# A change to a kernel

A Trainium2 kernel in Tile. Each change is traced through the code before it is run; then its result is given, and at the end why.

## The inputs

From the reference program:

~~~python
D_MODEL = 1024
BATCH = 1
SEQ = 2048
DEPTH = 1
PLE_DIM = 256
MLA_HEADS = 4
QK_NOPE_DIM = 128
QK_ROPE_DIM = 64
QK_HEAD_DIM = QK_NOPE_DIM + QK_ROPE_DIM
V_HEAD_DIM = 128
Q_LORA_RANK = 256
KV_LORA_RANK = 128
ROPE_THETA = 10000.0
MLA_WIDTH = MLA_HEADS * V_HEAD_DIM
Q_BLOCK = 128
MLSTM_HEADS = 4
MLSTM_HEAD_DIM = 128
MLSTM_WIDTH = MLSTM_HEADS * MLSTM_HEAD_DIM
CONV_WIDTH = 4
CHUNK = 64
D_MIX = MLA_WIDTH + MLSTM_WIDTH
IN_SIZES = (Q_LORA_RANK, KV_LORA_RANK, QK_ROPE_DIM, MLSTM_WIDTH, MLSTM_WIDTH, MLSTM_WIDTH, MLSTM_WIDTH, MLSTM_HEADS, MLSTM_HEADS)
D_IN = sum(IN_SIZES)
D_FF = ((8 * D_MODEL + 3 * 256 - 1) // (3 * 256)) * 256
EPS = 1e-6
kernel_name = "hymba_mla_mlstm_layer"
_drawn_inputs = setup_inputs
def setup_inputs(seed: int = 0) -> dict:
    key = jax.random.key(seed)
    ks = jax.random.split(key, 26)
    f32 = jnp.float32
    def nrm(k, shape, scale):
        return jax.random.normal(k, shape, f32) * scale
    def gain(k, shape):
        return 1.0 + 0.05 * jax.random.normal(k, shape, f32)
    L = DEPTH
    x = nrm(ks[0], (BATCH, SEQ, D_MODEL), 1.0)
    p = nrm(ks[1], (DEPTH, BATCH, SEQ, PLE_DIM), 1.0)
    offset = jax.random.randint(ks[2], (BATCH, 1), 0, 1024, dtype=jnp.int32)
    positions = (offset + jnp.arange(SEQ, dtype=jnp.int32)[None, :]).astype(jnp.int32)
    return {
        "x": x,
        "p": p,
        "positions": positions,
        "attn_pre_norm": gain(ks[3], (L, D_MODEL)),
        "attn_post_norm": gain(ks[4], (L, D_MODEL)),
        "w_in": nrm(ks[5], (L, D_MODEL, D_IN), D_MODEL ** -0.5),
        "q_norm": gain(ks[6], (L, Q_LORA_RANK)),
        "kv_norm": gain(ks[7], (L, KV_LORA_RANK)),
        "w_uq": nrm(ks[8], (L, Q_LORA_RANK, MLA_HEADS * QK_HEAD_DIM), Q_LORA_RANK ** -0.5),
        "w_ukv": nrm(ks[9], (L, KV_LORA_RANK, MLA_HEADS * (QK_NOPE_DIM + V_HEAD_DIM)), KV_LORA_RANK ** -0.5),
        "conv_w": nrm(ks[10], (L, CONV_WIDTH, 2 * MLSTM_WIDTH), CONV_WIDTH ** -0.5),
        "conv_b": nrm(ks[11], (L, 2 * MLSTM_WIDTH), 0.02),
        "gate_bias_i": nrm(ks[12], (L, MLSTM_HEADS), 0.1),
        "gate_bias_f": 3.0 + nrm(ks[13], (L, MLSTM_HEADS), 0.5),
        "mlstm_norm": gain(ks[14], (L, MLSTM_WIDTH)),
        "w_out": nrm(ks[15], (L, D_MIX, D_MODEL), D_MIX ** -0.5),
        "ffn_pre_norm": gain(ks[16], (L, D_MODEL)),
        "ffn_post_norm": gain(ks[17], (L, D_MODEL)),
        "w_gate": nrm(ks[18], (L, D_MODEL, D_FF), D_MODEL ** -0.5),
        "w_up": nrm(ks[19], (L, D_MODEL, D_FF), D_MODEL ** -0.5),
        "w_down": nrm(ks[20], (L, D_FF, D_MODEL), D_FF ** -0.5),
        "w_ple_proj": nrm(ks[21], (L, PLE_DIM, D_MODEL), PLE_DIM ** -0.5),
        "w_ple_gate": nrm(ks[22], (L, D_MODEL, D_MODEL), D_MODEL ** -0.5),
    }
def setup_inputs(seed=0):
    import zlib
    import numpy as np
    out = dict(_drawn_inputs(seed))
    spreads = {}
    factors = {'q_norm': 7.204,
     'kv_norm': 4.168,
     'conv_b': 28.607,
     'gate_bias_i': 200.0,
     'gate_bias_f': 30.832,
     'mlstm_norm': 8.0}
    for name, (base, spread) in spreads.items():
        noise = np.random.default_rng([zlib.crc32(name.encode()), seed]).standard_normal(out[name].shape)
        drawn = base * np.exp(spread * noise) if base else spread * noise
        out[name] = __import__('jax').numpy.asarray(drawn.astype(out[name].dtype))
    for name, factor in factors.items():
        out[name] = (out[name] * factor).astype(out[name].dtype)
    return out
~~~

## The kernel

This version passes the check below. Parts that the changes do not touch are left out, as marked.

~~~python
import math
from contextlib import ExitStack
import concourse.bass as bass
import concourse.tile as tile
from concourse import mybir
F32 = mybir.dt.float32
F32R = mybir.dt.float32r
I32 = mybir.dt.int32
AF = mybir.ActivationFunctionType
ALU = mybir.AluOpType
AX = mybir.AxisListType
PSUM = bass.MemoryType.PSUM
DRAM = bass.MemoryType.DRAM
P = 128
D = 1024
T = 2048
TB = 512
NB = T // TB
KD = D // P
# ... lines 20 to 22 left out
H = 4
# ... lines 24 to 29 left out
def two_pi_parts():
    import numpy as np
    from fractions import Fraction
    pi = Fraction("3.14159265358979323846264338327950288419716939937510582097494459")
    rest, parts = 2 * pi, []
    for _ in range(6):
        e = math.floor(math.log2(float(rest)))
        step = Fraction(2) ** (e - 10)
        part = (rest // step) * step
        parts.append(float(part))
        rest -= part
    return parts
# ... lines 42 to 48 stand in the diff
    def setup(self):
        nc, a = self.nc, self.a
        c = self.const = self.pool(self.ctx, "const")
        self.dram = self.pool(self.ctx, "dram", space=DRAM)
        def const(name, shape):
            t = c.tile(shape, F32, name=name)
            nc.scalar.dma_start(out=t, in_=a[name])
            return t
        self.vecs = const("vecs", [P, 48])
        self.ident = const("ident", [P, P])
        nc.vector.tensor_scalar(self.vecs[:, 8:10], self.vecs[:, 8:10], QK_SCALE, None, ALU.mult)
        self.convp = const("convp", [P, 40])
        self.ones = c.tile([P, P], F32, name="ones")
        nc.vector.memset(self.ones, 1.0)
        R = H * T // P
        self.cols = c.tile([P, 3, R], F32, name="g_cols")
        self.dec = c.tile([P, R], F32, name="g_dec")
        self.rmean = {}
        for n in (1024, 256, 128):
            self.rmean[n] = c.tile([P, 1], F32, name=f"rmean{n}")
# ... lines 69 to 75 stand in the diff
        self.so = [dt([H, P, 2 * TB], F32, name=f"so{i}") for i in range(2)]
        self.q_n = [dt([H, P, TB], F32, name=f"q_n{b}") for b in range(NB)]
        self.k_n = [dt([H, P, TB], F32, name=f"k_n{b}") for b in range(NB)]
        self.v_n = [dt([4, P, H * P], F32, name=f"v_n{b}") for b in range(NB)]
        self.q_r = [dt([2, P, TB], F32, name=f"q_r{b}") for b in range(NB)]
        self.k_r = [dt([64, TB], F32, name=f"k_r{b}") for b in range(NB)]
        self.mix = [dt([2 * H, P, TB], F32, name=f"mix{b}") for b in range(NB)]
        self.y1 = [dt([KD, P, TB], F32, name=f"y1_{b}") for b in range(NB)]
        self.h1 = [dt([KD, P, TB], F32, name=f"h1_{b}") for b in range(NB)]
# ... lines 85 to 91 stand in the diff
    def split(self, src, hi, lo, hi_eng="act", lo_eng="dve"):
        if hi_eng == "act":
            self.nc.scalar.copy(out=hi, in_=src)
        else:
            self.nc.vector.tensor_copy(out=hi, in_=src)
        self.tt(lo_eng, lo, src, hi.bitcast(F32), ALU.subtract)
    def mm3(self, out, w, x, start, stop):
        mm = self.nc.tensor.matmul
        mm(out, w[0], x[0], start=start, stop=False)
        mm(out, w[0], x[1], start=False, stop=False)
        mm(out, w[1], x[0], start=False, stop=stop)
    def rsqrt(self, pool, name, m, shape):
        v = self.nc.vector
        y = pool.tile(shape, F32, name=name + "_y", bufs=2)
        b = pool.tile(shape, F32, name=name + "_b", bufs=2)
        v.tensor_scalar(y.bitcast(I32), m.bitcast(I32), -0.5, MAGIC_RSQRT, ALU.mult, ALU.add)
        for _ in range(3):
            v.tensor_tensor(b, y, y, ALU.mult)
            v.scalar_tensor_tensor(b, b, -0.5, m, ALU.mult, ALU.mult)
            v.scalar_tensor_tensor(y, b, 1.5, y, ALU.add, ALU.mult)
        return y
    def rms_begin(self, pool, acc, n, name="nrm"):
        nc = self.nc
        st = self.aux()
        for j in range(4):
            nc.tensor.matmul(st[:, j:j + 1], acc[:, j * P:(j + 1) * P], self.rmean[n], start=True, stop=True)
# ... lines 118 to 142 stand in the diff
        return self.psx.tile([P, TB], F32, name="psx")
    def square_sum(self, acc, src, first, eng="pool"):
        nc, g = self.nc, self.g
        if first:
            nc.scalar.activation(out=acc, in_=src, func=AF.Square)
            return
        sq = g.tile([P, TB], F32, name="sq", bufs=self.sq_bufs)
        nc.scalar.activation(out=sq, in_=src, func=AF.Square)
        self.tt(eng, acc, acc, sq, ALU.add)
    def acc_tile(self):
        return self.g.tile([P, TB], F32, name="acc", bufs=self.acc_bufs)
    def load(self, src):
        t = self.g.tile([P, TB], F32, name="ld", bufs=self.ld_bufs)
        self.nc.sync.dma_start(out=t, in_=src)
        return t
    def x_pair(self, src, lo_eng="dve"):
        g = self.g
        hi = g.tile([P, TB], F32R, name="xh", bufs=28)
        lo = g.tile([P, TB], F32R, name="xl", bufs=28)
        self.split(src, hi, lo, "act", lo_eng)
        return hi, lo
    def w_pair(self, src, n=TB, lo_eng="dve"):
        g = self.g
        hi = g.tile([P, TB], F32R, name="wh", bufs=self.w_bufs)
        lo = g.tile([P, TB], F32R, name="wl", bufs=self.w_bufs)
        self.split(src[:, :n], hi[:, :n], lo[:, :n], "act", lo_eng)
        return hi, lo
    def w_load(self, src, n=TB):
        t = self.g.tile([P, TB], F32, name="wr", bufs=self.wr_bufs)
        self.nc.sync.dma_start(out=t[:, :n], in_=src)
        return t
    def x_ops(self, get):
        g, tt = self.g, self.tt
        ops = [[] for _ in range(7)]
# ... lines 177 to 184 stand in the diff
            ops[1].append(self.x_pair(t2, "pool"))
            ops[2].append(self.x_pair(b21, "pool"))
            tt("dve", b12, b22, b12, ALU.subtract)
            ops[3].append(self.x_pair(b12, "dve"))
            ops[4].append(self.x_pair(t1, "pool"))
            tt("dve", b21, t2, b21, ALU.subtract)
            ops[5].append(self.x_pair(b21, "dve"))
            ops[6].append(self.x_pair(b22, "pool"))
        return ops
    def w_ops(self, w1, w2):
        g, tt = self.g, self.tt
# ... lines 196 to 202 stand in the diff
        tt("dve", s2, s1, a11, ALU.subtract)
        o1 = self.w_pair(s2)
        o2 = self.w_pair(a12, lo_eng="pool")
        tt("pool", a21, a11, a21, ALU.subtract)
        o3 = self.w_pair(a21)
        o4 = self.w_pair(s1)
        o5 = self.w_pair(a22, lo_eng="pool")
        tt("dve", a12, a12, s2, ALU.subtract)
        o6 = self.w_pair(a12)
        return [o0, o1, o2, o3, o4, o5, o6]
    def strassen(self, xo, pairs, emit):
        nc, g, tt = self.nc, self.g, self.tt
        def ct():
            return g.tile([P, TB], F32, name="ct", bufs=self.ct_bufs)
        def prod(ps, w, x, kk, start, stop):
            s = slice(kk * P, (kk + 1) * P)
            self.mm3(ps, (w[0][:, s], w[1][:, s]), x[kk], start, stop)
        n = len(pairs)
        for j, (w1, w2) in enumerate(pairs):
            wo = self.w_ops(w1, w2)
            ps = [self.bank() for _ in range(7)]
            if j in (0, n - 1):
# ... lines 225 to 237 stand in the diff
            c1, u2, c2, u3, c5, c22 = (ct() for _ in range(6))
            nc.scalar.copy(out=c1, in_=p1)
            tt("dve", u2, p6, c1, ALU.add)
            nc.scalar.copy(out=c2, in_=p2)
            tt("pool", c1, c2, c1, ALU.add)
            emit(j, 0, 0, c1)
            tt("dve", u3, p7, u2, ALU.add)
            nc.scalar.copy(out=c5, in_=p5)
            tt("dve", c22, p5, u3, ALU.add)
            emit(j, 1, 1, c22)
            tt("dve", u3, u3, p4, ALU.subtract)
            emit(j, 1, 0, u3)
            tt("pool", u2, c5, u2, ALU.add)
            tt("dve", u2, p3, u2, ALU.add)
            emit(j, 0, 1, u2)
    def phase1(self):
        nc, a, V = self.nc, self.a, self.vecs
        st = ExitStack()
        with st:
            g = self.g = self.pool(st, "inp")
# ... lines 258 to 334 stand in the diff
                rot = []
                for i in range(2):
                    ps = self.bank()
                    for k in range(2):
# ... lines 339 to 345 stand in the diff
                    cs, sn = self.angles(b)
                    for z, (x, y, op) in enumerate(((0, 1, ALU.subtract), (1, 0, ALU.add))):
                        t1 = g.tile([P, TB], F32, name="ct", bufs=self.ct_bufs)
                        t2 = g.tile([P, TB], F32, name="ct", bufs=self.ct_bufs)
                        nc.vector.tensor_tensor(t1, rot[x], cs, ALU.mult)
                        nc.vector.tensor_tensor(t2, rot[y], sn, ALU.mult)
                        nc.gpsimd.tensor_tensor(t1, t1, t2, op)
                        nc.sync.dma_start(out=self.q_r[b][z], in_=t1)
                    self.rope_key(b, cs, sn)
    def angles(self, b):
        out = []
        for z in range(2):
            t = self.g.tile([P, TB], F32, name="ld", bufs=self.ld_bufs)
            for j in range(4):
                self.nc.sync.dma_start(out=t[32 * j:32 * j + 32, :], in_=self.cs[z, 32 * b:32 * b + 32, :])
            out.append(t)
        return out
    def rope_key(self, b, cs, sn):
        nc = self.nc
        tok = slice(b * TB, (b + 1) * TB)
        kc, ks = (self.g.tile([P, TB], F32, name="ld", bufs=self.ld_bufs) for _ in range(2))
        nc.sync.dma_start(out=kc[0:64], in_=self.kg[0:64, tok])
        nc.sync.dma_start(out=ks[0:32], in_=self.kg[32:64, tok])
        nc.sync.dma_start(out=ks[32:64], in_=self.kg[0:32, tok])
        nc.vector.tensor_tensor(kc[0:64], kc[0:64], cs[0:64], ALU.mult)
        nc.gpsimd.tensor_tensor(ks[0:64], ks[0:64], sn[0:64], ALU.mult)
# ... lines 372 to 410 stand in the diff
                    raws[i] = [g.tile([P, T2 + 3], F32, name="raw", bufs=2), 0]
                    raw = raws[i][0]
                    if tb == 0:
                        nc.gpsimd.memset(raw[:, 0:3], 0.0)
                    else:
                        nc.gpsimd.tensor_copy(out=raw[:, 0:3], in_=halo[:, i, :])
                raw = raws[i][0]
                nc.scalar.copy(out=raw[:, 3 + t * TB:3 + (t + 1) * TB], in_=c)
                raws[i][1] += 1
                if raws[i][1] == 2:
                    nc.gpsimd.tensor_copy(out=new_halo[:, i, :], in_=raw[:, T2:T2 + 3])
                    cw = self.convp[:, 5 * i:5 * i + 5]
                    for o in (0, TB):
                        cv = g.tile([P, TB], F32, name="cv", bufs=1)
                        nc.scalar.activation(out=cv, in_=raw[:, o:o + TB], func=AF.Identity,
                                             scale=cw[:, 0:1], bias=cw[:, 4:5])
                        for k in range(1, 4):
                            nc.vector.scalar_tensor_tensor(cv, raw[:, o + k:o + k + TB], cw[:, k:k + 1], cv,
                                                           ALU.mult, ALU.add)
                        nc.scalar.activation(out=cv, in_=cv, func=AF.Silu)
                        nc.sync.dma_start(out=self.qk[tb][i, :, o:o + TB], in_=cv)
            elif i < 16:
                nc.sync.dma_start(out=self.vT[tb][i - 12, :, t * TB:(t + 1) * TB], in_=c)
            else:
                h = i - 16
                nc.scalar.activation(out=c, in_=c, func=AF.Sigmoid)
                nc.gpsimd.tensor_tensor(c, c, V[:, 11 + h:12 + h].broadcast_to([P, TB]), ALU.mult)
# ... lines 438 to 487 stand in the diff
        with st:
            mp = self.mp = self.pool(st, "mlstm")
            self.psM = self.pool(st, "psM", bufs=2, space=PSUM)
            self.psO = self.pool(st, "psO", bufs=1, space=PSUM)
            self.psS = self.pool(st, "psS", bufs=3, space=PSUM)
            self.psT = self.pool(st, "psT", bufs=2, space=PSUM)
            self.Cst = mp.tile([P, H, 130], F32, name="Cst", bufs=2)
            nc.vector.memset(self.Cst, 0.0)
            self.mask2 = mp.tile([P, P], F32, name="mask2")
            nc.sync.dma_start(out=self.mask2, in_=a["mask_sl"])
            self.vaug = []
            for i in range(3):
                t = mp.tile([P, H, 130], F32, name=f"vaug{i}")
                nc.gpsimd.memset(t[:, :, 128:130], 1.0)
                self.vaug.append(t)
            self.attention(st)
    def gates(self):
# ... lines 505 to 507 left out
        R = H * NC
        def g(name, shape=(R, P)):
            return gp.tile(list(shape), F32, name="g_" + name, bufs=1)
        rows = []
        for _ in range(2):
            x = gp.tile([P, 4, P], F32, name="ct", bufs=self.ct_bufs)
# ... lines 514 to 516 left out
        self.rd = self.dram.tile([2, R, P], F32, name="g_rd")
        i16, f16 = rows[0:2]
        nc.sync.dma_start(out=i16, in_=self.kg[64:68].rearrange("h (c l) -> (h c) l", l=P))
        nc.sync.dma_start(out=f16, in_=self.kg[68:72].rearrange("h (c l) -> (h c) l", l=P))
        v.tensor_scalar(i16, i16, gb[:, 0:1], None, ALU.add)
        v.tensor_scalar(f16, f16, gb[:, 1:2], None, ALU.add)
        t, e = rows[2:4]
        v.scalar_tensor_tensor(t, f16, -1.0, f16, ALU.mult, ALU.max)
        act(out=e, in_=t, func=AF.Exp, scale=-1.0)
# ... lines 526 to 566 left out
    def mlstm(self, gi):
# ... lines 568 to 572 left out
        def bank():
            return self.psM.tile([P, TB], F32, name="ps_m")
# ... lines 575 to 582 left out
        for cc in range(2):
            c = 2 * gi + cc
            cs = slice(cc * P, (cc + 1) * P)
# ... lines 586 to 611 left out
            for hh in range(2):
                hs = (2 * hh, 2 * hh + 1)
                kv = bank().rearrange("p (a x) -> p a x", a=2)
# ... lines 615 to 642 left out
        for cc in range(2):
            cs = slice(cc * P, (cc + 1) * P)
# ... lines 645 to 649 left out
    def attention(self, st):
# ... lines 651 to 664 left out
        for h in range(H):
            self.kn, self.vn = [], []
            for qb in range(NB):
                self.kn.append(self.fetch(self.k_n[qb][h], "kn", 6))
                self.vn.append(self.fetch(self.v_n[qb][:, :, h * P:(h + 1) * P].rearrange("t p d -> p t d"), "vn", 6))
                if h == 0:
                    raw = ap.tile([P, TB], F32, name="araw", bufs=3)
                    for z in range(2):
                        nc.sync.dma_start(out=raw[64 * z:64 * z + 64], in_=self.k_r[qb])
                    hi, lo = (ap.tile([P, TB], F32R, name=f"kr{s}_{qb}") for s in range(2))
# ... lines 675 to 679 left out
    def fetch(self, src, name, bufs):
        ap = self.ap
        raw = ap.tile([P, TB], F32, name="araw", bufs=3)
# ... lines 683 to 686 left out
        hi = ap.tile([P, TB], F32R, name=name + "h", bufs=bufs)
        lo = ap.tile([P, TB], F32R, name=name + "l", bufs=bufs)
        self.split(raw, hi, lo, "act", "pool")
        return hi, lo
    def attend(self, h, qb):
# ... lines 692 to 695 left out
        raw = ap.tile([P, TB], F32, name="araw", bufs=3)
# ... lines 697 to 699 left out
        nc.scalar.copy(out=qr, in_=raw)
# ... lines 701 to 705 left out
        for j in range(4):
            qs = slice(j * P, (j + 1) * P)
            for c in range(nch):
                diag = c == qb
# ... lines 710 to 730 left out
        else:
            rs = ap.tile([P, 4], F32, name="rs", bufs=2)
# ... lines 733 to 739 left out
            v.tensor_tensor(fac, fac, rs.unsqueeze(2).broadcast_to([P, 4, nch]), ALU.mult)
        for c in range(nch):
            for j in range(4):
# ... lines 743 to 746 left out
                else:
                    nc.gpsimd.tensor_tensor(sl, sl, fac[:, j, c:c + 1].broadcast_to([P, w]), ALU.mult)
        o_ps = self.psO.tile([P, TB], F32, name="ps_o")
        nkt = 4 * qb + 4
        for kt in range(nkt):
            j0 = max(0, kt - 4 * qb)
            t_ps = self.psT.tile([P, TB], F32, name="ps_t")
            kc = slice((kt % 4) * P, (kt % 4 + 1) * P)
            for j in range(j0, 4):
                nc.tensor.transpose(t_ps[:, j * P:(j + 1) * P], pt[j, kt // 4][:, kc], self.ident)
            c0 = j0 * P
# ... lines 758 to 760 left out
            else:
                th = ap.tile([P, TB], F32R, name="pth", bufs=3)
                tl = ap.tile([P, TB], F32R, name="ptl", bufs=3)
                ph, pl = th[:, c0:], tl[:, c0:]
                a0, b0 = c0, 0
            nc.scalar.copy(out=ph[:, b0:], in_=t_ps[:, c0:])
            v.tensor_tensor(pl[:, b0:], t_ps[:, c0:], ph[:, b0:].bitcast(F32), ALU.subtract)
            vk = (vn[kt // 4][0][:, kc], vn[kt // 4][1][:, kc])
            self.mm3(o_ps[:, a0:], vk, (ph, pl), kt == 0, kt == nkt - 1)
        o = ap.tile([P, TB], F32, name="ao", bufs=2)
        nc.scalar.copy(out=o, in_=o_ps)
        nc.sync.dma_start(out=self.mix[qb][h], in_=o)
    def phase3(self):
        nc, a, V = self.nc, self.a, self.vecs
        st = ExitStack()
        with st:
            g = self.g = self.pool(st, "ffn")
# ... lines 778 to 784 stand in the diff
                for t in range(2):
                    accs[2 * tb + t] = self.acc_tile()
                seen = set()
                def emit(j, n, t, c):
                    b = 2 * tb + t
                    nc.sync.dma_start(out=dst[b][2 * j + n], in_=c)
                    self.square_sum(accs[b], c, b not in seen)
                    seen.add(b)
                self.strassen(xo, [(w[2 * j], w[2 * j + 1]) for j in range(nt // 2)], emit)
            acc1 = {}
            def first_norm(b, r):
                acc = self.acc_tile()
                for n in range(KD):
                    y = self.load(self.y1[b][n])
                    x = self.load(a["xT"][n, :, b * TB:(b + 1) * TB])
                    nc.vector.scalar_tensor_tensor(y, y, V[:, 16 + n:17 + n], r, ALU.mult, ALU.mult)
                    nc.vector.tensor_tensor(y, y, x, ALU.add)
                    nc.sync.dma_start(out=self.h1[b][n], in_=y)
                    self.square_sum(acc, y, n == 0)
                if b < 2:
                    self.later.append(lambda: rf.__setitem__(b, self.rms_begin(g, acc, 1024, f"rf{b}")))
                else:
                    self.rms_later(acc, 1024, lambda r: make_f(b, r))
            def make_f(b, r):
                for n in range(KD):
                    x = self.load(self.h1[b][n])
                    nc.vector.scalar_tensor_tensor(x, x, V[:, 24 + n:25 + n], r, ALU.mult, ALU.mult)
                    nc.sync.dma_start(out=self.f[b][n], in_=x)
                f_done.append(b)
            for tb in range(2):
                xo = self.x_ops(lambda k, t: self.load(self.mix[2 * tb + t][k]))
                linear(xo, a["w_out"], KD, tb, self.y1, acc1)
                for b in (2 * tb, 2 * tb + 1):
                    self.rms_later(acc1[b], 1024, lambda r, b=b: first_norm(b, r))
            for tb in range(2):
                def get(k, t):
                    b = 2 * tb + t
                    x = self.load(self.h1[b][k])
                    nc.vector.scalar_tensor_tensor(x, x, V[:, 24 + k:25 + k], r[t], ALU.mult, ALU.mult)
                    return x
# ... lines 825 to 833 left out
            for b in range(NB):
                xs = [self.x_pair(self.load(self.hf[b][k]), "pool" if k % 3 == 0 else "dve") for k in range(KF)]
                acc = self.acc_tile()
                for n in range(KD):
                    ps = self.bank()
# ... lines 839 to 847 left out
                    y = g.tile([P, TB], F32, name="ct", bufs=self.ct_bufs)
# ... lines 849 to 856 left out
    def second_norm(self, b, r):
        nc, V = self.nc, self.vecs
# ... lines 859 to 878 left out
    def embed(self, tb, xo):
        nc, a, g = self.nc, self.a, self.g
        pp = []
        for t in range(2):
            for k in range(2):
                x = self.load(a["pT"][k, :, (2 * tb + t) * TB:(2 * tb + t + 1) * TB])
                hi = g.tile([P, TB], F32R, name="acc", bufs=self.acc_bufs)
                lo = g.tile([P, TB], F32R, name="ppl", bufs=4)
# ... lines 887 to 889 left out
        def emit(j, n, t, c):
# ... lines 891 to 896 left out
            ps = self.aux()
# ... lines 898 to 904 left out
            else:
                hi, lo = xo[0][i] if i < 4 else xo[6 if t else 2][i - 4]
# ... lines 907 to 918 left out
def layout(inp):
# ... lines 920 to 931 left out
    kg = np.zeros((D, P), np.float32)
# ... lines 933 to 935 left out
    a["w_in"] = f(tiles(np.concatenate([w[:, 0:384], kg, mq, mk, mv, mo], axis=1)))
# ... lines 937 to 939 left out
    a["w_uq"] = f(tiles(np.concatenate(cols, axis=1)).transpose(1, 0, 2).reshape(P, 1536))
# ... lines 941 to 948 left out
    vecs = np.zeros((P, 48), np.float32)
# ... lines 950 to 958 left out
    a["ropec"] = f(np.tile(inv, 4)[:, None])
# ... lines 960 to 980 left out
~~~

## The check

Each version is built for the chip and then run in the instruction-level simulator with its race detector on. The run must end, and the outputs must be finite and agree with the reference within bounds. A version can fail by a data race, a semaphore race, a deadlock, NaN or inf, wrong values, a read of memory that it has not written, or a refusal by the build. The simulator fills memory that was never written with NaN and refuses most reads of bytes that still belong to an earlier tile. Tile gives a tile its slot at its first write; tiles of one tag take their slots in the order in which the code first writes them, while other ready work may be reordered; a deadlock over slots is found when the kernel is built.

## Change 1, to the kernel above

~~~diff
--- before.py
+++ after.py
@@ -42,7 +42,7 @@
 class Layer:
     def __init__(self, ctx, tc, a):
         self.ctx, self.tc, self.nc, self.a = ctx, tc, tc.nc, a
-        self.later = []
+        self.later, self.side = [], []
     def pool(self, stack, name, bufs=1, space=None):
         kw = {} if space is None else {"space": space}
         return stack.enter_context(self.tc.tile_pool(name=name, bufs=bufs, **kw))
@@ -69,7 +69,6 @@
             nc.vector.memset(self.rmean[n], 1.0 / n)
         dt = self.dram.tile
         self.lat_raw = [dt([3, P, TB], F32, name=f"lat_raw{b}") for b in range(NB)]
-        self.lat = [dt([3, P, TB], F32, name=f"lat{b}") for b in range(NB)]
         self.kg = dt([72, T], F32, name="kg")
         self.qk = [dt([8, P, 2 * TB], F32, name=f"qk{i}") for i in range(2)]
         self.vT = [dt([H, P, 2 * TB], F32, name=f"vT{i}") for i in range(2)]
@@ -85,7 +84,6 @@
         self.hf = [dt([KF, P, TB], F32, name=f"hf{b}") for b in range(NB)]
         self.y2 = [dt([KD, P, TB], F32, name=f"y2_{b}") for b in range(NB)]
         self.f = [dt([KD, P, TB], F32, name=f"f{b}") for b in range(NB)]
-        self.u = [dt([KD, P, TB], F32, name=f"u{b}") for b in range(2)]
         self.h2 = [dt([KD, P, TB], F32, name=f"h2_{b}") for b in range(NB)]
     def tt(self, eng, out, x, y, op):
         (self.nc.gpsimd if eng == "pool" else self.nc.vector).tensor_tensor(out=out, in0=x, in1=y, op=op)
@@ -118,25 +116,35 @@
         m = pool.tile([P, 4], F32, name=name + "_m", bufs=2)
         nc.vector.tensor_scalar(m, st[:, 0:4], EPS, None, ALU.add)
         return self.rsqrt(pool, name, m, [P, 4])
-    def rms_end(self, pool, y):
+    def rms_diag(self, pool, y):
+        dg = pool.tile([P, 4, P], F32, name="tt", bufs=self.tt_bufs)
+        self.nc.vector.tensor_tensor(dg, self.ident.unsqueeze(1).broadcast_to([P, 4, P]),
+                                     y.unsqueeze(2).broadcast_to([P, 4, P]), ALU.mult)
+        return dg
+    def rms_end(self, pool, y, dg=None):
         nc = self.nc
+        if dg is None:
+            dg = self.rms_diag(pool, y)
         rb = self.aux()
-        for j in range(4):
-            dg = pool.tile([P, P], F32, name="nrm_dg", bufs=1)
-            nc.vector.tensor_scalar(dg, self.ident, y[:, j:j + 1], None, ALU.mult)
-            nc.tensor.matmul(rb[:, j * P:(j + 1) * P], self.ones, dg, start=True, stop=True)
+        nc.tensor.matmul(rb, self.ones, dg.rearrange("p a b -> p (a b)"), start=True, stop=True)
         r = pool.tile([P, TB], F32, name="nrm_r", bufs=2)
         nc.scalar.copy(out=r, in_=rb)
         return r
     def rms_later(self, acc, n, then):
         def begin():
             y = self.rms_begin(self.g, acc, n)
-            self.later.append(lambda: then(self.rms_end(self.g, y)))
+            def diag():
+                dg = self.rms_diag(self.g, y)
+                self.later.append(lambda: then(self.rms_end(self.g, y, dg)))
+            self.later.append(diag)
         self.later.append(begin)
     def run_later(self):
         todo, self.later = self.later, []
         for f in todo:
             f()
+    def tick(self):
+        if self.side:
+            self.side.pop(0)()
     def bank(self):
         return self.ps.tile([P, TB], F32, name="ps")
     def aux(self):
@@ -177,8 +185,8 @@
         for kk in range(4):
             b11, b12 = get(kk, 0), get(kk, 1)
             b21, b22 = get(4 + kk, 0), get(4 + kk, 1)
-            t1 = g.tile([P, TB], F32, name="tt", bufs=2)
-            t2 = g.tile([P, TB], F32, name="tt", bufs=2)
+            t1 = g.tile([P, TB], F32, name="tt", bufs=self.tt_bufs)
+            t2 = g.tile([P, TB], F32, name="tt", bufs=self.tt_bufs)
             ops[0].append(self.x_pair(b11, "pool"))
             tt("dve", t1, b12, b11, ALU.subtract)
             tt("dve", t2, b22, t1, ALU.subtract)
@@ -196,7 +204,7 @@
         a11, a12 = self.w_load(w1[:, 0:512]), self.w_load(w1[:, 512:1024])
         a21, a22 = self.w_load(w2[:, 0:512]), self.w_load(w2[:, 512:1024])
         def tmp():
-            return g.tile([P, TB], F32, name="st", bufs=2)
+            return g.tile([P, TB], F32, name="tt", bufs=self.tt_bufs)
         s1, s2 = tmp(), tmp()
         tt("pool", s1, a21, a22, ALU.add)
         o0 = self.w_pair(a11, lo_eng="pool")
@@ -225,13 +233,16 @@
                 for kk in range(4):
                     for i in range(7):
                         prod(ps[i], wo[i], xo[i], kk, kk == 0, kk == 3)
-                    if kk == 1:
+                        if i in (2, 5):
+                            self.tick()
+                    if kk in (0, 2):
                         self.run_later()
             else:
                 for i in range(7):
                     for kk in range(4):
                         prod(ps[i], wo[i], xo[i], kk, kk == 0, kk == 3)
-                    if i == 3:
+                    self.tick()
+                    if i in (1, 3, 5):
                         self.run_later()
             self.run_later()
             p1, p6, p2, p7, p5, p4, p3 = ps
@@ -258,77 +269,157 @@
             self.ps = self.pool(st, "ps", bufs=7, space=PSUM)
             self.psx = self.pool(st, "psx", bufs=1, space=PSUM)
             self.ld_bufs, self.w_bufs, self.ct_bufs = 5, 7, 8
-            self.wr_bufs, self.acc_bufs, self.sq_bufs = 5, 2, 1
-            halo = None
-            rs, xo = {}, {}
-            def x_src(k, b):
-                return a["xT"][k, :, b * TB:(b + 1) * TB]
-            def stats(t, get):
-                acc = self.acc_tile()
-                for k in range(KD):
-                    self.square_sum(acc, get(k, t), k == 0, "pool" if k % 2 else "dve")
-                return acc
-            def next_u(t, r):
-                for k in range(KD):
-                    x = self.load(x_src(k, 2 + t))
-                    nc.vector.scalar_tensor_tensor(x, x, V[:, k:k + 1], r, ALU.mult, ALU.mult)
-                    nc.sync.dma_start(out=self.u[t][k], in_=x)
-            def next_stats(t):
-                acc = stats(t, lambda k, t: self.load(x_src(k, 2 + t)))
-                self.rms_later(acc, 1024, lambda r: next_u(t, r))
+            self.wr_bufs, self.acc_bufs, self.sq_bufs, self.tt_bufs = 5, 2, 1, 3
+            self.acc_l, self.y_l = {}, {}
+            x0, rs = self.lead()
             def ops(get):
                 def unit(k, t):
                     x = get(k, t)
                     nc.vector.scalar_tensor_tensor(x, x, V[:, k:k + 1], rs[t], ALU.mult, ALU.mult)
                     return x
                 return self.x_ops(unit)
-            self.rope_tables()
-            first = {}
-            def keep(k, t):
-                if (k, t) not in first:
-                    if k == 7:
-                        x = g.tile([P, TB], F32, name="ld", bufs=self.ld_bufs)
+            def next_x(k, t):
+                return self.load(a["xT"][k, :, (2 + t) * TB:(3 + t) * TB])
+            ys = {}
+            def next_stats():
+                for t in range(2):
+                    acc = self.acc_tile()
+                    for k in range(KD):
+                        self.square_sum(acc, next_x(k, t), k == 0, "pool" if k % 2 else "dve")
+                        yield
+                    self.later.append(lambda t=t, acc=acc: ys.__setitem__(t, self.rms_begin(g, acc, 1024, "ys")))
+            self.side = list(self.rope_steps())
+            halo = self.project(0, ops(lambda k, t: x0[k, t]), None, next_stats())
+            while 1 not in ys:
+                self.run_later()
+            rs = [self.rms_end(g, ys[t]) for t in range(2)]
+            self.queries(0)
+            xo = ops(next_x)
+            self.project(1, xo, halo, None)
+            self.queries(1)
+    def lead(self):
+        nc, a, g, V = self.nc, self.a, self.g, self.vecs
+        w, n = {}, 4
+        def weight(i, o):
+            raw = self.w_load(a["w_in"][i][:, o * 512:(o + 1) * 512])
+            if (i, o) == (3, 1):
+                hi, lo = (g.tile([P, TB], F32R, name="ct", bufs=self.ct_bufs) for _ in range(2))
+                self.split(raw, hi, lo, "act", "pool")
+                return hi, lo
+            return self.w_pair(raw, lo_eng="pool" if i % 2 else "dve")
+        def tl(name, dt=F32):
+            return g.tile([P, TB], dt, name=name, bufs=self.ld_bufs if name == "ld" else 28)
+        pair = [(tl("xh", F32R), tl("xl", F32R)) for _ in range(KD)]
+        rs, x0 = {}, {}
+        for name, at in (("ld", (0, 4, 10, 14, 17)), ("xh", (1, 3, 11, 13, 2, 7)), ("xl", (5, 15, 12, 6, 16))):
+            for i in at:
+                x0[i % 10, i // 10] = tl(name)
+        for t in range(2):
+            ps = [self.bank() for _ in range(n)]
+            acc = g.tile([P, TB], F32, name="ct", bufs=self.ct_bufs)
+            for k in range(KD):
+                x = x0[k, t]
+                hi, lo = pair[k]
+                nc.sync.dma_start(out=x, in_=a["xT"][k, :, t * TB:(t + 1) * TB])
+                nc.scalar.activation(out=hi, in_=x, func=AF.Copy, scale=V[:, k:k + 1])
+                nc.vector.scalar_tensor_tensor(lo, x, V[:, k:k + 1], hi.bitcast(F32), ALU.mult, ALU.subtract)
+                for i in range(n):
+                    if t == 0 and k % 4 == 0:
+                        w[i, k // 4] = weight(i, k // 4)
+                    s = slice(k % 4 * P, (k % 4 + 1) * P)
+                    wi = w[i, k // 4]
+                    self.mm3(ps[i], (wi[0][:, s], wi[1][:, s]), (hi, lo), k == 0, k == KD - 1)
+                self.square_sum(acc, x, k == 0, "pool")
+                if k == 2:
+                    self.run_later()
+            rs[t] = self.rms_end(g, self.rms_begin(g, acc, 1024))
+            for i in (2, 3, 0, 1):
+                c = g.tile([P, TB], F32, name="ct", bufs=self.ct_bufs)
+                nc.vector.tensor_tensor(c, ps[i], rs[t], ALU.mult)
+                self.latent(0, i, t, c)
+        return x0, rs
+    def latent(self, tb, i, t, c):
+        nc = self.nc
+        b = 2 * tb + t
+        if i == 3:
+            nc.sync.dma_start(out=self.kg[:, b * TB:(b + 1) * TB], in_=c[:72])
+            return
+        nc.sync.dma_start(out=self.lat_raw[b][i], in_=c)
+        kind = "kv" if i == 2 else "q"
+        first = (b, kind) not in self.acc_l
+        if first:
+            self.acc_l[b, kind] = self.acc_tile()
+        acc = self.acc_l[b, kind]
+        self.square_sum(acc, c, first)
+        if i == 2 or not first:
+            def begin():
+                self.y_l[b, kind] = self.rms_begin(self.g, acc, 128 if i == 2 else 256, "y" + kind)
+            self.later.append(begin)
+    def put(self, ps, dst, shape=None):
+        c = self.g.tile([P, TB], F32, name="ct", bufs=self.ct_bufs)
+        self.nc.scalar.copy(out=c, in_=ps)
+        self.nc.sync.dma_start(out=dst, in_=c if shape is None else c.rearrange("p (j d) -> p j d", j=shape))
+    def keys_values(self, tb):
+        nc, a, g, V = self.nc, self.a, self.g, self.vecs
+        st = {}
+        def normalise(t):
+            b = 2 * tb + t
+            if t == 0:
+                for z in range(2):
+                    st[z] = g.tile([P, 2 * TB + 3], F32R, name="raw", bufs=2)
+            x = self.load(self.lat_raw[b][2])
+            r = self.rms_end(g, self.y_l[b, "kv"])
+            nc.vector.scalar_tensor_tensor(x, x, V[:, 10:11], r, ALU.mult, ALU.mult)
+            s = slice(t * TB, (t + 1) * TB)
+            self.split(x, st[0][:, s], st[1][:, s], "act", "pool")
+        def weight(c0):
+            raw = self.w_load(a["w_ukv"][:, c0:c0 + 256], 256)
+            hi, lo = (g.tile([P, 256], F32R, name="wu" + z, bufs=1) for z in "hl")
+            self.split(raw[:, :256], hi, lo, "act", "pool")
+            st["w", c0] = hi, lo
+        def k_step(hh, i, t):
+            w = st["w", hh * 256]
+            s, x = slice(i * P, (i + 1) * P), slice(t * TB, (t + 1) * TB)
+            ps = self.aux()
+            self.mm3(ps, (w[0][:, s], w[1][:, s]), (st[0][:, x], st[1][:, x]), True, True)
+            self.put(ps, self.k_n[2 * tb + t][2 * hh + i])
+        def v_step(hh, t, jj):
+            w = st["w", 512 + hh * 256]
+            ps = self.aux()
+            for j in range(2):
+                s = slice(t * TB + (2 * jj + j) * P, t * TB + (2 * jj + j + 1) * P)
+                self.mm3(ps[:, j * 256:(j + 1) * 256], (st[0][:, s], st[1][:, s]), w, True, True)
+            dst = self.v_n[2 * tb + t][2 * jj:2 * jj + 2, :, hh * 256:(hh + 1) * 256]
+            self.put(ps, dst.rearrange("j p d -> p j d"), 2)
+        steps = [lambda: normalise(0), lambda: normalise(1)]
+        order = [c for hh in range(2) for c in (hh * 256, 512 + hh * 256)]
+        for n, c0 in enumerate(order):
+            new = []
+            hh = (c0 % 512) // 256
+            for x in range(2):
+                for y in range(2):
+                    if c0 < 512:
+                        new.append(lambda hh=hh, x=x, y=y: k_step(hh, x, y))
                     else:
-                        x = g.tile([P, TB], F32, name="xh" if k % 4 < 2 else "xl", bufs=28)
-                    nc.sync.dma_start(out=x, in_=x_src(k, t))
-                    first[k, t] = x
-                return first[k, t]
-            for k in (0, 4, 1, 5, 2, 6, 3, 7):
-                for t in range(2):
-                    keep(k, t)
-            for t in range(2):
-                rs[t] = self.rms_end(g, self.rms_begin(g, stats(t, keep), 1024))
-            xo = ops(keep)
-            halo = self.project(0, xo, None, next_stats)
-            self.up_proj(0)
-            xo = self.x_ops(lambda k, t: self.load(self.u[t][k]))
-            self.project(1, xo, halo, None)
-            self.up_proj(1)
-    def up_proj(self, tb):
-        nc, a, g = self.nc, self.a, self.g
-        lat = [[self.x_pair(self.load(self.lat[2 * tb + t][i]), "pool") for i in range(3)] for t in range(2)]
-        def put(ps, dst):
-            c = g.tile([P, TB], F32, name="ct", bufs=self.ct_bufs)
-            nc.scalar.copy(out=c, in_=ps)
-            nc.sync.dma_start(out=dst, in_=c)
-        def weight(name, c0):
-            return self.w_pair(self.w_load(a[name][:, c0:c0 + 512]), lo_eng="pool")
-        wk, wv = weight("w_ukv", 0), weight("w_ukv", 512)
+                        new.append(lambda hh=hh, x=x, y=y: v_step(hh, x, y))
+            at = len(steps) - (1 if n == 0 else 3)
+            old = steps[at]
+            steps[at] = lambda old=old, c0=c0: (old(), weight(c0))
+            steps += new
+        return steps
+    def queries(self, tb):
+        nc, a, g, V = self.nc, self.a, self.g, self.vecs
+        lat = []
         for t in range(2):
             b = 2 * tb + t
-            ckv = lat[t][2]
-            for h in range(H):
-                ps = self.bank()
-                s = slice(h * P, (h + 1) * P)
-                self.mm3(ps, (wk[0][:, s], wk[1][:, s]), ckv, True, True)
-                put(ps, self.k_n[b][h])
-            for j in range(4):
-                ps = self.bank()
-                s = slice(j * P, (j + 1) * P)
-                self.mm3(ps, (ckv[0][:, s], ckv[1][:, s]), wv, True, True)
-                put(ps, self.v_n[b][j])
+            r = self.rms_end(g, self.y_l[b, "q"])
+            lat.append([])
+            for i in range(2):
+                x = self.load(self.lat_raw[b][i])
+                nc.vector.scalar_tensor_tensor(x, x, V[:, 8 + i:9 + i], r, ALU.mult, ALU.mult)
+                lat[t].append(self.x_pair(x, "pool"))
         for i0 in (2, 0, 1):
-            w = weight("w_uq", i0 * 512)
+            w = self.w_pair(self.w_load(a["w_uq"][:, i0 * 512:(i0 + 1) * 512]), lo_eng="pool")
             for t in range(2):
                 b = 2 * tb + t
                 cq = lat[t]
@@ -339,7 +430,7 @@
                         s = slice((2 * i + k) * P, (2 * i + k + 1) * P)
                         self.mm3(ps, (w[0][:, s], w[1][:, s]), cq[k], k == 0, k == 1)
                     if i0 < 2:
-                        put(ps, self.q_n[b][2 * i0 + i])
+                        self.put(ps, self.q_n[b][2 * i0 + i])
                     else:
                         rot.append(ps)
                 if i0 == 2:
@@ -372,39 +463,26 @@
         nc.vector.tensor_tensor(kc[0:32], kc[0:32], ks[0:32], ALU.subtract)
         nc.vector.tensor_tensor(kc[32:64], kc[32:64], ks[32:64], ALU.add)
         nc.sync.dma_start(out=self.k_r[b], in_=kc[0:64])
-    def project(self, tb, xo, halo, between):
+    def project(self, tb, xo, halo, stats):
         nc, a, g, V = self.nc, self.a, self.g, self.vecs
         T2 = 2 * TB
         new_halo = g.tile([P, 8, 3], F32, name="halo", bufs=2)
-        raws, acc_q, acc_kv = {}, {}, {}
-        order = [(2, 3), (0, 1)] + [(4 + 2 * i, 5 + 2 * i) for i in range(8)]
-        def normalise(b, idx, r, g0):
-            for j, i in enumerate(idx):
-                x = self.load(self.lat_raw[b][i])
-                nc.vector.scalar_tensor_tensor(x, x, V[:, g0 + j:g0 + j + 1], r, ALU.mult, ALU.mult)
-                nc.sync.dma_start(out=self.lat[b][i], in_=x)
+        raws = {}
+        order = [(12, 13)] + [(4 + 2 * i, 5 + 2 * i) for i in range(4)] + [(14, 15), (16, 17), (18, 19)]
+        if tb == 1:
+            order = [(2, 3), (0, 1)] + order
         def emit(j, n, t, c):
             i = order[j][n]
+            at = i, t
             b = 2 * tb + t
-            if tb == 1 and (j, n, t) == (3, 0, 0):
+            if tb == 1 and at == (4, 0):
                 self.gates()
-            if between is not None and j in (5, 6) and (n, t) == (0, 0):
-                between(j - 5)
-            if i == 3:
-                nc.sync.dma_start(out=self.kg[:, b * TB:(b + 1) * TB], in_=c[:72])
-            elif i < 3:
-                nc.sync.dma_start(out=self.lat_raw[b][i], in_=c)
-                accs, last = (acc_kv, True) if i == 2 else (acc_q, t in acc_q)
-                if t not in accs:
-                    accs[t] = self.acc_tile()
-                    self.square_sum(accs[t], c, True)
-                else:
-                    self.square_sum(accs[t], c, False)
-                if last:
-                    if i == 2:
-                        self.rms_later(accs[t], 128, lambda r: normalise(b, (2,), r, 10))
-                    else:
-                        self.rms_later(accs[t], 256, lambda r: normalise(b, (0, 1), r, 8))
+            if stats is not None and (n, t) != (0, 1):
+                next(stats, None)
+            if at == (14, 0):
+                self.side += self.keys_values(tb)
+            if i < 4:
+                self.latent(tb, i, t, c)
             elif i < 12:
                 i -= 4
                 if i not in raws:
@@ -438,50 +516,62 @@
                 nc.sync.dma_start(out=self.so[tb][h, :, t * TB:(t + 1) * TB], in_=c)
         w = a["w_in"]
         self.strassen(xo, [(w[p], w[q]) for p, q in order], emit)
+        while self.side:
+            self.tick()
         return new_halo
-    def rope_tables(self):
+    def rope_steps(self):
         nc, a, g = self.nc, self.a, self.g
         v, stt, ts, tt = nc.vector, nc.vector.scalar_tensor_tensor, nc.vector.tensor_scalar, nc.vector.tensor_tensor
         c2 = two_pi_parts()
-        def tl(name, dt=F32):
-            return g.tile([P, TB], dt, name="xh", bufs=28)
-        pos = tl("pos", I32)
-        for b in range(NB):
-            nc.scalar.dma_start(out=pos[32 * b:32 * b + 32, :],
-                                in_=a["positions"][b * TB:(b + 1) * TB].partition_broadcast(32))
-        r = tl("r")
-        ropec = g.tile([P, 1], F32, name="ropec")
-        nc.scalar.dma_start(out=ropec, in_=a["ropec"])
-        v.tensor_copy(out=r, in_=pos)
-        ts(r, r, ropec[:, 0:1], None, ALU.mult)
-        k, kh, kl = tl("k"), tl("kh", F32R), tl("kl")
-        for parts in (c2, c2[:4]):
+        f = math.factorial
+        m = {}
+        self.cs = self.dram.tile([2, P, TB], F32, name="cs")
+        def load():
+            ropec = m["ropec"] = g.tile([P, 1], F32, name="ropec")
+            nc.scalar.dma_start(out=ropec, in_=a["ropec"])
+            t = [g.tile([P, 2 * TB + 3], F32, name="raw", bufs=2) for _ in range(2)]
+            r, k, kl, kh = (t[i // 2][:, i % 2 * TB:(i % 2 + 1) * TB] for i in range(4))
+            pos = k.bitcast(I32)
+            for b in range(NB):
+                nc.scalar.dma_start(out=pos[32 * b:32 * b + 32, :],
+                                    in_=a["positions"][b * TB:(b + 1) * TB].partition_broadcast(32))
+            v.tensor_copy(out=r, in_=pos)
+            ts(r, r, ropec[:, 0:1], None, ALU.mult)
+            m["t"] = r, k, kl, kh
+        def turns():
+            r, k, kl, kh = m["t"]
             ts(k, r, 1.0 / (2.0 * math.pi), MAGIC_ROUND, ALU.mult, ALU.add)
             ts(k, k, MAGIC_ROUND, None, ALU.subtract)
-            v.tensor_copy(out=kh, in_=k)
-            tt(kl, k, kh.bitcast(F32), ALU.subtract)
+            v.tensor_copy(out=kh.bitcast(F32R), in_=k)
+            tt(kl, k, kh, ALU.subtract)
+        def reduce(parts):
+            r, k, kl, kh = m["t"]
             for c in parts:
-                stt(r, kh.bitcast(F32), -c, r, ALU.mult, ALU.add)
+                stt(r, kh, -c, r, ALU.mult, ALU.add)
                 stt(r, kl, -c, r, ALU.mult, ALU.add)
-        h, z, s, co = tl("h"), tl("z"), tl("s"), tl("c")
-        ts(h, r, 0.5, None, ALU.mult)
-        tt(z, h, h, ALU.mult)
-        f = math.factorial
-        ts(s, z, 1.0 / f(13), None, ALU.mult)
-        for d, sg in ((11, -1), (9, 1), (7, -1), (5, 1), (3, -1)):
-            stt(s, s, sg / f(d), z, ALU.add, ALU.mult)
-        stt(s, s, 1.0, h, ALU.add, ALU.mult)
-        ts(co, z, 1.0 / f(12), None, ALU.mult)
-        for d, sg in ((10, -1), (8, 1), (6, -1), (4, 1), (2, -1)):
-            stt(co, co, sg / f(d), z, ALU.add, ALU.mult)
-        ts(co, co, 1.0, None, ALU.add)
-        sin, cos = k, kl
-        stt(sin, s, 2.0, co, ALU.mult, ALU.mult)
-        stt(cos, s, -2.0, s, ALU.mult, ALU.mult)
-        ts(cos, cos, 1.0, None, ALU.add)
-        self.cs = self.dram.tile([2, P, TB], F32, name="cs")
-        nc.scalar.dma_start(out=self.cs[0], in_=cos)
-        nc.scalar.dma_start(out=self.cs[1], in_=sin)
+        def square():
+            h, co, s, z = m["t"]
+            ts(h, h, 0.5, None, ALU.mult)
+            tt(z, h, h, ALU.mult)
+            ts(s, z, 1.0 / f(13), None, ALU.mult)
+            ts(co, z, 1.0 / f(12), None, ALU.mult)
+        def series(w, coefs):
+            h, co, s, z = m["t"]
+            x = co if w else s
+            for d, sg in coefs:
+                stt(x, x, sg / f(d), z, ALU.add, ALU.mult)
+        def last():
+            h, co, s, z = m["t"]
+            stt(s, s, 1.0, h, ALU.add, ALU.mult)
+            ts(co, co, 1.0, None, ALU.add)
+            stt(h, s, 2.0, co, ALU.mult, ALU.mult)
+            stt(z, s, -2.0, s, ALU.mult, ALU.mult)
+            ts(z, z, 1.0, None, ALU.add)
+            nc.scalar.dma_start(out=self.cs[0], in_=z)
+            nc.scalar.dma_start(out=self.cs[1], in_=h)
+        return [load, turns, lambda: reduce(c2[:3]), lambda: reduce(c2[3:]), turns, lambda: reduce(c2[:4]), square,
+                lambda: series(0, ((11, -1), (9, 1), (7, -1), (5, 1), (3, -1))),
+                lambda: series(1, ((10, -1), (8, 1), (6, -1), (4, 1), (2, -1))), last]
     def phase2(self):
         nc, a = self.nc, self.a
         st = ExitStack()
@@ -778,7 +868,7 @@
             self.ps = self.pool(st, "ps", bufs=7, space=PSUM)
             self.psx = self.pool(st, "psx", bufs=1, space=PSUM)
             self.ld_bufs, self.w_bufs, self.ct_bufs = 5, 7, 7
-            self.wr_bufs, self.acc_bufs, self.sq_bufs = 5, 4, 1
+            self.wr_bufs, self.acc_bufs, self.sq_bufs, self.tt_bufs = 5, 4, 1, 4
             rf, f_done = {}, []
             self.h2_done = 0
             def linear(xo, w, nt, tb, dst, accs, copy_eng="act"):
~~~

### Trace

1. The diff in order.
- `Layer.__init__` gains `side`. `lat` and `u` DRAM tiles are removed.
- `rms_end` uses one [P,4,P] diagonal in tag `tt` and one matmul. `rms_later` gains a stage, and `tick` is new.
- `x_ops` and `w_ops` share tag `tt` with `tt_bufs` (3 in phase 1, 4 in phase 3). Tag `st` is gone.
- `strassen` calls `tick` and more `run_later`.
- `phase1` is rebuilt around `lead`, `latent`, `keys_values` and `queries`, touching tags `ld`, `xh`, `xl`, `ct`, `acc`, `nrm_r`, `wu*` and `raw`.
- `project` has a new order and drains `side`.
- `rope_tables` becomes `rope_steps` in two `raw` tiles.
- `phase3` sets `tt_bufs`.

2. `rms_diag`: the ident view [P,4,P] times y broadcast gives block j = ident scaled by y[:, j]. `dg.rearrange("p a b -> p (a b)")` has 512 columns and `rb` is [P,TB] fp32, which is 2 KiB, so one bank. The Trainium skill's PSUM page allows 512 fp32 columns per matmul. Operands are legal and the values equal those of the four old matmuls.

3. `lead`, coverage of x0. The indices 0,4,10,14,17 / 1,3,11,13,2,7 / 5,15,12,6,16 give (k,t) = (i%10, i//10). For t=0 that is k = 0,4,1,3,2,7,5,6. For t=1 it is k = 0,4,7,1,3,5,2,6. All 16 exist. The DMAs in the loop write each one before its activation reads it.

4. `lead`, weights. Eight (i,o) pairs are alive until the t=1 products end. Seven use `wh`/`wl` with 7 slots, and (3,1) uses two `ct` slots. `ct` then holds 2 weights, an acc and the c tiles, and there are 8 slots. The banks are 4 per t out of 7, and those of t=0 are drained by the c multiplies. This does not block.

5. `xh` in the first `x_ops`. Before kk=3, 21 pairs are live and (3,0), (3,1), (7,0) sit in `xh`, so 4 of 28 slots are free. The pairs for b11, t2, b21 and b12 take them. The pair for t1 then takes the slot of (3,0), the pair for the new b21 takes that of (3,1), and the last takes that of (7,0), which has just been split. Exactly enough. The eight pair tiles of `lead` end with its matmuls.

6. Rope steps and `raw`. The ten steps are `load, turns, ..., last`. In project 0, j=0 gives 2 ticks per kk, 8 in all, and j=1 gives one per i, 7 more. The tenth falls within the j=1 products, and the first conv `raw` is made in the j=1 `emit`. Both slots are free by then. `self.cs` is written before `queries(0)` reads it in `angles`.

7. `keys_values` starts at (14,0), j=5. There are 18 steps. j=6 pops 7 and j=7 pops 8, and the closing `while self.side` pops the rest. Weight `c0=0` loads in step 1 before the first k_step. Each later weight is written two k or v steps before the previous one's last use in code, with `wu` at bufs=1. Its copy waits, yet the two remaining steps need only `psx`, `ct` and the old weight, so other ready work resolves it.

8. `next_stats`: `(n, t) != (0, 1)` gives 3 calls per j, 24 in all, against 16 yields plus the final resume. Call 9 queues `rms_begin` for t=0 and takes the second acc. Call 17 queues t=1. The lead accs are consumed by `run_later` in j=0. Tag `acc` with 2 slots holds, and `ys_y` with 2 slots holds both y.

9. y for kv and q: `ykv_y` and `yq_y` have 2 slots each. kv of tb=0 is read by `normalise` in project 0, and q of tb=0 by `queries(0)`. Both precede the tb=1 writes.

10. Tag `nrm_r`, `bufs=2`. In `lead`, rs[0] and rs[1] take both slots, and `ops(lambda k, t: x0[k, t])` consumes them before `normalise` asks for another. Is the second round alike? The code is
`rs = [self.rms_end(g, ys[t]) for t in range(2)]`, then `self.queries(0)`, then `xo = ops(next_x)`.
Both slots go to the new rs tiles. Their only readers are the `unit` multiplies within `ops(next_x)`, since the closure reads the rebound `rs`. `queries(0)` stands between and calls `r = self.rms_end(g, self.y_l[b, "q"])` for b=0, the third tile of the tag. It can get a slot only when rs[0] or rs[1] has had all 8 of its reads.

11. Can the `unit` work be reordered ahead of the blocked copy? Each `unit` needs `next_x`, a tile of tag `ld`, which has `self.ld_bufs` = 5. In code order `ld` is first written thus after the copy blocks: lat_raw[0][0], lat_raw[0][1], lat_raw[1][0], lat_raw[1][1], then in `i0 == 2` `angles(0)` writes cs and sn, then kc and ks, and more for b=1. `next_x` comes after all of them.
- Loads 1 to 4 can land, but their reader multiplies by `r`, which has no slot, so they stay held.
- Load 5, cs, can land. Its readers are the rope key multiply and the multiplies by `rot`, and `rot` needs `cq`, the pair made from the blocked x.
- Load 6, sn, needs a slot of the five, and none comes free.

So `next_x` never gets its slot, rs is never read, `nrm_r` is never released, and `r` is never written. The cycle is nrm_r (queries) → rs readers → ld (next_x) → ld (sn) → lat_raw readers → nrm_r. It does not depend on the schedule, since tiles of a tag are first written in code order.

12. Could a sixth `ld` slot arise from somewhere earlier? Earlier `ld` users (stats loads, normalise) complete and leave five free, which is the best case already counted. The tag takes no other size or bufs in phase 1.

13. Remaining places. Space: `st` (4 KiB) and `nrm_dg` (0.5 KiB) go, one more `tt` (2 KiB) and `wu` (2 KiB) come, so growth is small. In project 1, j=0 and j=1 accs are drained by `run_later` in the next j. In `rms_later` the `diag` stage holds one `tt` slot until the next run, and `w_ops` asks for two of four in phase 3. Several deferred norms there depend on lines left out, so no claim is made.

14. Weighing. Rope, x0 coverage, `xh` and the kv steps close by count. The one certain fault is that two `nrm_r` tiles are held across `queries(0)`, which needs a third, with `ld` too small for later work to get past it. It would be met while the kernel is being scheduled, before any data is computed. The forecast is a deadlock over slots.

Verdict before the run: it deadlocks (chance of passing: 6 in 100).

### Result

The version deadlocked.

~~~text
DeadlockException: Deadlock detected!
Tile ld_2649 (needed by I-2650, InstDMACopy from kernel.py::451) is waiting for a slot of tag 'ld' (without tag= or offset=, a tile's tag is its name) of pool 'inp' (bufs=5); all of that tag's slots are held by ld_2590, ld_2597, ld_2610, ld_2617, ld_2644.
Tile wr_3158 (needed by I-3159, InstDMACopy from kernel.py::180) is waiting for a slot of tag 'wr' (without tag= or offset=, a tile's tag is its name) of pool 'inp' (bufs=5); all of that tag's slots are held by wr_2999, wr_3001, wr_3003, wr_3005, wr_3156.
Tile raw_3925 (needed by I-3926, InstTensorCopy from kernel.py::494) is waiting for a slot of tag 'raw' (without tag= or offset=, a tile's tag is its name) of pool 'inp' (bufs=2); all of that tag's slots are held by raw_3738, raw_3744.
Tile psx_2606 (needed by I-2607, InstMatmult from kernel.py::129) is waiting for a slot of tag 'psx' (without tag= or offset=, a tile's tag is its name) of pool 'psx' (bufs=1); all of that tag's slots are held by psx_2586.
Tile nrm_r_2588 (needed by I-2589, InstTensorCopy from kernel.py::131) is waiting for a slot of tag 'nrm_r' (without tag= or offset=, a tile's tag is its name) of pool 'inp' (bufs=2); all of that tag's slots are held by nrm_r_2576, nrm_r_2582.
If the tiles on a line above must be live at the same time, raise bufs= for their tag or give some of them another tag.
  line 1066, in kernel: with tile.TileContext(nc, schedule_with_timeline_sim=True) as tc:
~~~

## Trying a fix

Steps 10 and 11 found it: nrm_r_2576 and nrm_r_2582 are the two new rs tiles, nrm_r_2588 is the third, requested by queries(0), and ld_2649 is the load that then finds all five ld slots held. Making rs after queries(0) breaks the cycle without another buffer.

~~~diff
--- before.py
+++ after.py
@@ -293,6 +293,6 @@
             while 1 not in ys:
                 self.run_later()
+            self.queries(0)
             rs = [self.rms_end(g, ys[t]) for t in range(2)]
-            self.queries(0)
             xo = ops(next_x)
             self.project(1, xo, halo, None)
~~~

The two norms in queries(0) now take and release nrm_r in turn, and rs is made directly before ops(next_x) reads it. The ys_y tag keeps its two small tiles across the call, with no other user, and no space is added. The ld loads of queries drain before next_x. What remains is a fault this one hid, above all in gates or phase3, where lines are left out; that is the larger share of the risk. Chance of passing: 77 in 100.

The patched version passed the check.

The run confirms that this order schedules and that counts, space and values pass the check; the patched version was not run on a chip. It cures the fault. The first `ops(next_x)` multiplies could not run ahead of the norms of `queries(0)` in the failed order either, because their `ld` tiles are first written after those of the call. The printed code shows no other place to mend.

## Why change 1 failed

The rule is the one given under the check: tiles of one tag are first written in code order, so a later reader of `rs` cannot pass earlier requests of `ld`. Before the change no `rs` was held here: `next_u` stored the normalised input of the second half in `self.u`, `xo` loaded it from there, and `up_proj` asked for no `nrm_r` tile.

On a chip. The build stops while the instructions are being ordered, so no program exists and nothing reaches a chip.

The trace in hindsight. Two side remarks are wrong or incomplete, and neither bears on the verdict. Step 13 speaks of small growth, but its own figures are 4.5 KiB gone against 4 KiB come; they leave out the small `ys`, `ykv` and `yq` norm tiles. Step 8 has the accs of `lead` consumed in j=0, but those of t=0 are already consumed by the `run_later` at k == 2 of t=1 inside `lead`; only those of t=1 wait for j=0.

Steps 10 and 11 decided it. The trace did not mention the wait on `psx`, which follows from the same blocked copy. The patched version leaves the tags, slots and counts of steps 4 to 9 as they were, so its pass settles that they and the space fit. Step 13 left the deferred norms of phase 3 open because of left-out lines, and that pass settles them too.

To carry over. When a change holds tiles of a small tag across a call, count the tiles of that tag the call makes. Then check whether the holders' readers can run first, given the order in which their other tags, here `ld`, are first written.
